# A change to a kernel

A Trainium2 kernel in Tile. Each change is traced through the code before it is run; then its result is given, and at the end why.

## The inputs

From the reference program:

~~~python
D_MODEL = 1024
BATCH = 1
SEQ = 1024
DEPTH = 1
DEC_BATCH = 8
DEC_SEQ = 4
PAST_LEN = 2048
PAGE_SIZE = 128
HEAD_DIM = 64
N_HEADS = D_MODEL // HEAD_DIM
N_CHUNK_HEADS = N_HEADS // 2
N_ATTN_HEADS = N_HEADS - N_CHUNK_HEADS
N_KV_HEADS = 2
Q_PER_KV = N_ATTN_HEADS // N_KV_HEADS
CHUNK_WIDTH = N_CHUNK_HEADS * HEAD_DIM
ATTN_WIDTH = N_ATTN_HEADS * HEAD_DIM
KV_WIDTH = N_KV_HEADS * HEAD_DIM
IN_WIDTH = 2 * CHUNK_WIDTH + ATTN_WIDTH + 2 * KV_WIDTH
SPLITS = (CHUNK_WIDTH, 2 * CHUNK_WIDTH, 2 * CHUNK_WIDTH + ATTN_WIDTH, 2 * CHUNK_WIDTH + ATTN_WIDTH + KV_WIDTH)
CHUNK = 128
WINDOW = 128
D_FF = 4 * D_MODEL
EPS = 1e-6
ATTN_SCALE = HEAD_DIM ** -0.5
kernel_name = 'hymba_chunkmlp_swa_sink_step'
_drawn_inputs = setup_inputs
def setup_inputs(seed: int = 0) -> dict:
    key = jax.random.key(seed)
    ks = jax.random.split(key, 20)
    f32 = jnp.float32
    win = min(WINDOW, PAST_LEN)
    nrm = lambda k, shape: jax.random.normal(k, shape, f32)
    return {
        'x_prompt': nrm(ks[0], (BATCH, SEQ, D_MODEL)),
        'x_sample': nrm(ks[1], (DEC_BATCH, DEC_SEQ, D_MODEL)),
        'cache_win_k': nrm(ks[2], (DEPTH, DEC_BATCH, win, N_KV_HEADS, HEAD_DIM)),
        'cache_win_v': nrm(ks[3], (DEPTH, DEC_BATCH, win, N_KV_HEADS, HEAD_DIM)),
        'w_in': nrm(ks[4], (DEPTH, D_MODEL, IN_WIDTH)) * D_MODEL ** -0.5,
        'g_pre_mix': 1.0 + 0.05 * nrm(ks[5], (DEPTH, D_MODEL)),
        'ln_v_g': 1.0 + 0.05 * nrm(ks[6], (DEPTH, CHUNK_WIDTH)),
        'ln_v_b': 0.02 * nrm(ks[7], (DEPTH, CHUNK_WIDTH)),
        'w_spatial': nrm(ks[8], (DEPTH, N_CHUNK_HEADS, CHUNK, CHUNK)) * 0.5 * CHUNK ** -0.5,
        'b_spatial': 1.0 + 0.1 * nrm(ks[9], (DEPTH, N_CHUNK_HEADS, CHUNK)),
        'attn_sinks': 0.5 * nrm(ks[10], (DEPTH, N_KV_HEADS, Q_PER_KV)),
        'g_out_chunk': 1.0 + 0.05 * nrm(ks[11], (DEPTH, CHUNK_WIDTH)),
        'g_out_attn': 1.0 + 0.05 * nrm(ks[12], (DEPTH, ATTN_WIDTH)),
        'w_o': nrm(ks[13], (DEPTH, CHUNK_WIDTH + ATTN_WIDTH, D_MODEL)) * (CHUNK_WIDTH + ATTN_WIDTH) ** -0.5,
        'g_post_mix': 1.0 + 0.05 * nrm(ks[14], (DEPTH, D_MODEL)),
        'g_pre_ffn': 1.0 + 0.05 * nrm(ks[15], (DEPTH, D_MODEL)),
        'w_up': nrm(ks[16], (DEPTH, D_MODEL, D_FF)) * D_MODEL ** -0.5,
        'w_down': nrm(ks[17], (DEPTH, D_FF, D_MODEL)) * D_FF ** -0.5,
        'g_post_ffn': 1.0 + 0.05 * nrm(ks[18], (DEPTH, D_MODEL)),
    }
def setup_inputs(seed=0):
    import zlib
    import numpy as np
    out = dict(_drawn_inputs(seed))
    spreads = {}
    factors = {'ln_v_b': 2.851}
    for name, (base, spread) in spreads.items():
        noise = np.random.default_rng([zlib.crc32(name.encode()), seed]).standard_normal(out[name].shape)
        drawn = base * np.exp(spread * noise) if base else spread * noise
        out[name] = __import__('jax').numpy.asarray(drawn.astype(out[name].dtype))
    for name, factor in factors.items():
        out[name] = (out[name] * factor).astype(out[name].dtype)
    return out
~~~

## The kernel

This version passes the check below. Parts that the changes do not touch are left out, as marked.

~~~python
from contextlib import ExitStack
import concourse.bass as bass
import concourse.tile as tile
from concourse import mybir
from concourse.masks import make_identity
from concourse._compat import with_exitstack
F32 = mybir.dt.float32
F32R = mybir.dt.float32r
BF16 = mybir.dt.bfloat16
AF = mybir.ActivationFunctionType
ALU = mybir.AluOpType
PSUM = bass.MemoryType.PSUM
DRAM = bass.MemoryType.DRAM
P = 128
D = 1024
KT = D // P
NCH = 8
S = NCH * P
NB = 8
L = 4
NS = NB * L
T = S + NS
HD = 64
NQ = 4
DFF = 4096
NFT = DFF // P
FB = 4
NFB = NFT // FB
EPS = 1e-6
GC = 0.7978845608028654
GA = 0.044715
TB = [(0, NS + 3 * P), (NS + 3 * P, 3 * P), (NS + 6 * P, 2 * P)]
TBT = [(NCH, 0, 1, 2), (3, 4, 5), (6, 7)]
GB = 4
@with_exitstack
def hymba_step(ctx: ExitStack, tc: tile.TileContext, a: dict):
    nc = tc.nc
    vec, act, pool, pe = nc.vector, nc.scalar, nc.gpsimd, nc.tensor
    def load(out, in_):
        tc.keep_in_program_order(nc.sync.dma_start(out=out, in_=in_))
    deferred = []
    def store(out, in_):
        deferred.append((out, in_))
    def flush():
        for out, in_ in deferred:
            tc.keep_in_program_order(nc.scalar.dma_start(out=out, in_=in_))
        deferred.clear()
    def mm(out, lhsT, rhs, start, stop):
        tc.keep_in_program_order(pe.matmul(out, lhsT, rhs, start=start, stop=stop))
    def transpose(out, in_, n):
        tc.keep_in_program_order(pe.transpose(out, in_, ident[:n, :n]))
    const = ctx.enter_context(tc.tile_pool(name="const", bufs=1))
    small = ctx.enter_context(tc.tile_pool(name="small", bufs=3))
    hpool = ctx.enter_context(tc.tile_pool(name="hpool", bufs=1))
    wpool = ctx.enter_context(tc.tile_pool(name="wpool", bufs=16))
    stage = ctx.enter_context(tc.tile_pool(name="stage", bufs=3))
    psum = ctx.enter_context(tc.tile_pool(name="psum", bufs=4, space=PSUM))
    dpool = ctx.enter_context(tc.tile_pool(name="dpool", bufs=1, space=DRAM))
    ident = const.tile([P, P], F32, name="ident")
    make_identity(nc, ident)
    neghalf = const.tile([P, GB], F32, name="neghalf")
    vec.memset(neghalf, -0.5)
    g_mix = const.tile([P, KT], F32, name="g_mix")
    g_out = const.tile([P, KT], F32, name="g_out")
    rstd1 = const.tile([P, NCH + 1], F32, name="rstd1")
    hT_hi = hpool.tile([P, KT, T], F32R, name="hT_hi")
    hT_lo = hpool.tile([P, KT, T], F32R, name="hT_lo")
    pcm = ExitStack()
    spool = pcm.enter_context(tc.tile_pool(name="spool", bufs=1))
    sT = spool.tile([P, KT, 2 * NS], F32R, name="sT")
    merged_d = dpool.tile([T, D], F32, name="merged_d")
    x2_d = dpool.tile([T, D], F32, name="x2_d")
    kv_d = dpool.tile([NS, 2 * P], F32, name="kv_d")
    order = [NCH] + list(range(NCH))
    def rows(t):
        return NS if t == NCH else P
    def cols(t):
        return slice(0, NS) if t == NCH else slice(NS + t * P, NS + (t + 1) * P)
    def prow(t):
# ... lines 80 to 89 stand in the diff
    def rms_scale(out, ssq, width, eps):
        ms = small.tile([P, GB], F32, name="ms")
        r, n = ssq.shape
        vec.tensor_scalar(ms[:r, :n], ssq, 1.0 / width, eps, ALU.mult, ALU.add)
        pool.tensor_tensor(out, ms[:r, :n], neghalf[:r, :n], ALU.pow)
    def rms_scale2(out, ms2):
        ms = small.tile([P, GB], F32, name="ms")
        r = ms2.shape[0]
        vec.scalar_tensor_tensor(ms[:r, 0:1], ms2[:, 0:1], EPS, ms2[:, 1:2], ALU.add, ALU.add)
        pool.tensor_tensor(out, ms[:r, 0:1], neghalf[:r, 0:1], ALU.pow)
    def raw_load(src, shape):
        raw = stage.tile([P, D], F32, name="raw")
        v = raw if len(shape) == 2 else raw.rearrange("p (a b) -> p a b", a=shape[1])
        v = v if len(shape) > 2 else v[:, :shape[1]]
        load(v, src)
        return v
    def unit():
        return wpool.tile([P, 2, 512], F32R, name="w")
    def zbank():
        return psum.tile([P, 512], F32, name="z")
    def tbank():
        return psum.tile([P, 512], F32, name="t")
    TERMS = ((0, 0), (0, 1), (1, 0))
    def gemm3(pss, lhs, rhs):
        n = len(lhs)
        for k in range(n):
            for i, (p, q) in enumerate(TERMS):
                for ps, rk in zip(pss, rhs[k]):
                    mm(ps, lhs[k][p], rk[q], k == 0 and i == 0, k == n - 1 and i == 2)
                yield
    def gemm2(pss, lhs, rhs):
        n = len(lhs)
        for k in range(n):
            for i in range(2):
                for ps, rk in zip(pss, rhs[k]):
                    mm(ps, lhs[k], rk[i], k == 0 and i == 0, k == n - 1 and i == 1)
                yield
    def gemm_x(t, pss, rhs):
        if t == NCH:
            return gemm2([ps[:2 * NS] for ps in pss], [sT[:, k] for k in range(KT)], rhs)
        c = cols(t)
        return gemm3(pss, [(hT_hi[:, k, c], hT_lo[:, k, c]) for k in range(KT)], rhs)
    def fold(t, ps):
        if t != NCH:
            return ps
        f = stage.tile([P, D], F32, name="raw")
        n = ps.shape[1]
        act.copy(f[:NS, 512:512 + n], ps[NS:2 * NS])
        vec.tensor_tensor(f[:NS, :n], ps[:NS], f[:NS, 512:512 + n], ALU.add)
        return f[:, :n]
    def run(g, n=None):
        if n is None:
            for _ in g:
                pass
        else:
            for _ in range(n):
                if next(g, g) is g:
                    return
    def chain(*gs):
        for g in gs:
            yield from g
    def hl(tile_, *idx):
# ... lines 152 to 164 stand in the diff
            load(xT[:, :, :r], a["xT_sample"] if t == NCH else a["xT_prompt"][t])
# ... lines 166 to 178 stand in the diff
            vec.tensor_scalar(rs8[:r], rs, -HD ** -0.5, None, ALU.mult)
            return rs, rs8
        wq, wkv = [], []
        def load_qkv():
            for k in range(KT):
                if k % 2 == 0:
                    raw = raw_load(a["w_qkv"][k * P:(k + 1) * P, :], [P, 768])
                else:
                    raw = sp.tile([P, NK], F32, name="sc", bufs=2)[:, 0:768]
                    load(raw, a["w_qkv"][k * P:(k + 1) * P, :])
                gain = g_mix[:, k:k + 1]
                w = unit()
                split(w[:, 0], w[:, 1], raw[:, 0:512], gain)
                wq.append(w)
                if k % 2 == 0:
                    w = unit()
                ws = slice((k % 2) * 256, (k % 2) * 256 + 256)
                w = w if k % 2 == 0 else wkv_t[-1]
                if k % 2 == 0:
                    wkv_t.append(w)
                split(w[:, 0, ws], w[:, 1, ws], raw[:, 512:768], gain)
                wkv.append((w[:, 0, ws], w[:, 1, ws]))
        wkv_t = []
        class Proj:
# ... lines 203 to 208 stand in the diff
                yield from gemm_x(self.t, [self.zq, self.zk], [[hl(wq[k]), wkv[k]] for k in range(KT)])
# ... lines 210 to 215 stand in the diff
                self.kvn = qp.tile([P, 256], F32, name="kvn")
# ... lines 217 to 222 stand in the diff
                    transpose(tq[:, j * r:(j + 1) * r], self.qn[:r, j, :], r)
                transpose(tk[:, 0:r], self.kvn[:r, 0:P], r)
                self.qT = qp.tile([P, 2, NQ * P], F32R, name="qT")
                split(self.qT[:, 0, 0:NQ * r], self.qT[:, 1, 0:NQ * r], tq[:, 0:NQ * r])
                if t < NCH:
                    split(kT_hi[:, prow(t)], kT_lo[:, prow(t)], tk[:, 0:P])
                else:
                    split(cT_hi[:, NB * P:NK], cT_lo[:, NB * P:NK], tk[:, 0:NS])
                v = self.kvn[:r, P:2 * P]
                if t < NCH:
                    self.v = qp.tile([P, 2, 2, HD], F32R, name="v", bufs=4)
                    split(self.v[:, :, 0], self.v[:, :, 1], v.rearrange("p (k d) -> p k d", k=2))
                    if t == NCH - 1:
# ... lines 236 to 242 stand in the diff
            junk = qp.tile([P, 512], BF16, name="junk", bufs=1)
            ssq = small.tile([P, 1], F32, name="ssqb")
            act.activation(junk[:r], on[:r], AF.Square, accum_out=ssq[:r])
            rb = small.tile([P, 1], F32, name="rb")
            rms_scale(rb[:r], ssq[:r], 512, EPS)
            vec.tensor_scalar(on[:r], on[:r], rb[:r], None, ALU.mult)
            store(merged_d[cols(t), 512:1024], on[:r])
        def inverse_sum(nsink, nm, lsum, n):
            e = small.tile([P, 8], F32, name="esink")
            vec.tensor_tensor(e[:, :n], nm, nsink, ALU.subtract)
            act.activation(e[:, :n], e[:, :n], AF.Exp)
            rz = small.tile([P, 8], F32, name="rz")
# ... lines 255 to 260 stand in the diff
            NK = NB * P + NS
            slope_s = sp.tile([P, 2], F32, name="slope_s")
            nsink_s = sp.tile([P, 2], F32, name="nsink_s")
            prepare(NCH)
            load_qkv()
            cur = Proj(NCH)
            prepare(0)
            cur.scales = stats(NCH)
            load(slope_s, a["slope_sample"])
            load(nsink_s, a["sink_sample"])
            load(nsink_b, a["sinks_b"])
            pool.tensor_scalar(nsink_s, nsink_s, -1.0, 0.0, ALU.mult, ALU.add)
            pool.tensor_scalar(nsink_b, nsink_b, -1.0, 0.0, ALU.mult, ALU.add)
# ... lines 274 to 283 stand in the diff
            kraw = raw_load(a["kT_cache"], [P, NB * P])
            split(cT_hi[:, 0:NB * P], cT_lo[:, 0:NB * P], kraw)
# ... lines 286 to 299 stand in the diff
            scs = [sp.tile([P, NK], F32, name="sc", bufs=2) for _ in range(2)]
            nms = [small.tile([P, 4], F32, name="m_s") for _ in range(2)]
            cuts = [(0, 512), (512, 512), (NB * P, NS)]
            for i, (c0, n) in enumerate(cuts):
                ps = [tbank() for _ in range(2)]
                gs = []
                for kv in range(2):
                    rr = slice(kv * HD, (kv + 1) * HD)
                    gs.append(gemm3([ps[kv][:, 0:n]], [(cur.qT[rr, 0, 0:qn], cur.qT[rr, 1, 0:qn])],
                                    [[(cT_hi[rr, c0:c0 + n], cT_lo[rr, c0:c0 + n])]]))
                for _ in TERMS:
                    for g in gs:
                        next(g)
                for kv in range(2):
                    vec.scalar_tensor_tensor(scs[kv][:, c0:c0 + n], dist_s[:, c0:c0 + n], slope_s[:, kv:kv + 1],
                                             ps[kv][:, 0:n], ALU.mult, ALU.add)
                    vec.tensor_reduce(nms[kv][:, i:i + 1], scs[kv][:, c0:c0 + n], mybir.AxisListType.X, ALU.min)
            run(bg, 26)
            lsums, rzs = [], []
            for kv in range(2):
                vec.tensor_copy(nms[kv][:, 3:4], nsink_s[:, kv:kv + 1])
                nm = small.tile([P, 1], F32, name="nm_s")
                vec.tensor_reduce(nm, nms[kv], mybir.AxisListType.X, ALU.min)
                lsum = small.tile([P, 1], F32, name="l_s")
                act.activation(scs[kv], scs[kv], AF.Exp, scale=-1.0, bias=nm, accum_out=lsum)
                rz = inverse_sum(nsink_s[:, kv:kv + 1], nm, lsum, 1)
                vec.tensor_scalar(scs[kv], scs[kv], rz[:, 0:1], None, ALU.mult)
            for kv in range(2):
                rr = slice(kv * HD, (kv + 1) * HD)
                pT = sp.tile([P, 2, (NB + 1) * P], F32R, name="pT")
                for b0 in range(0, NB + 1, 4):
                    nb = min(4, NB + 1 - b0)
                    kk = NS if b0 == NB else P
                    tp = tbank()
                    for b in range(b0, b0 + nb):
                        transpose(tp[:kk, (b - b0) * P:(b - b0 + 1) * P], scs[kv][:, b * P:b * P + kk], P)
                    bb = slice(b0 * P, (b0 + nb) * P)
                    split(pT[:kk, 0, bb], pT[:kk, 1, bb], tp[:kk, 0:nb * P])
# ... lines 338 to 354 stand in the diff
                    transpose(tp[:NS, j * P:(j + 1) * P], oT[:, j, :], P)
                on = qp.tile([P, 512], F32, name="on")
                vec.tensor_copy(on[:NS], tp[:NS])
                store_b(NCH, on)
            run(bg, 2)
            tail()
            tail = None
            flush()
# ... lines 363 to 401 stand in the diff
                nm = small.tile([P, 8], F32, name="m")
                lsum = small.tile([P, 8], F32, name="lsum")
                scs, lhs, rhs = [], [[], []], [[], []]
                for kv in range(2):
                    scs.append(cp.tile([P, NQ, 2 * P], F32, name="sc", bufs=3))
                for jj in range(2):
                    ps = [tbank().rearrange("p (j c) -> p j c", j=2) for _ in range(2)]
                    for j2 in range(2):
                        js = slice((2 * jj + j2) * P, (2 * jj + j2 + 1) * P)
                        gs = []
                        for kv in range(2):
                            rr = slice(kv * HD, (kv + 1) * HD)
                            gs.append(gemm3([ps[kv][:, j2, 0:nk]], [(cur.qT[rr, 0, js], cur.qT[rr, 1, js])],
                                            [[(kT_hi[rr, k0:k0 + nk], kT_lo[rr, k0:k0 + nk])]]))
                        for _ in TERMS:
                            for g in gs:
                                next(g)
                    for kv in range(2):
                        for j2 in range(2):
                            j = 2 * jj + j2
                            h = kv * NQ + j
                            vec.tensor_tensor_reduce(
                                scs[kv][:, j, 0:nk], ps[kv][:, j2, 0:nk], bias[:, h, 2 * P - nk:2 * P], 1.0,
# ... lines 425 to 434 stand in the diff
                        tp = tbank()
                        for j in range(NQ):
                            transpose(tp[:, j * P:(j + 1) * P], scs[kv][:, j, blk * P:(blk + 1) * P], P)
                        pT = cp.tile([P, 2, 512], F32R, name="pT", bufs=3)
                        split(pT[:, 0, :], pT[:, 1, :], tp)
# ... lines 440 to 462 stand in the diff
                        transpose(tp[:, j * P:(j + 1) * P], oT[:, j, :], P)
                    on = qp.tile([P, 512], F32, name="on")
                    vec.tensor_tensor(on.rearrange("p (j k d) -> p j k d", j=NQ, k=2),
                                      tp.rearrange("p (j k d) -> p j k d", j=NQ, k=2),
                                      rz.rearrange("p (k j) -> p j k", k=2).unsqueeze(3)
                                      .to_broadcast([P, NQ, 2, HD]), ALU.mult)
                    store_b(t, on)
                before = cur
            run(bg)
            tail()
# ... lines 473 to 480 stand in the diff
        load(ln_g, a["ln_g"].to_broadcast([P, 512]))
        load(ln_b, a["ln_b"].to_broadcast([P, 512]))
        bs = gp.tile([P, 8], F32, name="bs")
        bs_s = gp.tile([NS, 8], F32, name="bs_s")
        load(bs, a["bs"])
        load(bs_s, a["bs_sample"])
        load(g_out, a["g_out"])
        wsm = gp.tile([NS, 8, L], F32, name="wsm")
        load(wsm, a["wsT_sample"])
        wss = gp.tile([NS, 8, NB, L], F32, name="wss")
        pool.tensor_copy(wss, wsm.unsqueeze(2).to_broadcast([NS, 8, NB, L]))
        pool.affine_select(wss, wss, [[0, 8], [L, NB], [1, L]], ALU.is_ge, 0.0, base=0, channel_multiplier=-1)
        pool.affine_select(wss, wss, [[0, 8], [-L, NB], [0, L]], ALU.is_ge, 0.0, base=0, channel_multiplier=1)
        wss_hl = gp.tile([NS, 2, 8, NS], F32R, name="wss_hl")
        wsr = raw_load(a["wsT"], [P, 8, P])
        pool.affine_select(wsr, wsr, [[0, 8], [1, P]], ALU.is_ge, 0.0, base=0, channel_multiplier=-1)
        ws_hl = gp.tile([P, 2, 8, P], F32R, name="ws_hl")
        wo = []
        def load_wo(ks):
            for k in ks:
                raw = raw_load(a["w_o"][k * P:(k + 1) * P, :], [P, D])
                for h in range(2):
                    w = unit()
                    split(w[:, 0], w[:, 1], raw[:, h * 512:(h + 1) * 512], g_out[:, k:k + 1])
                    wo.append(w)
        def merge_load(t, p, tag):
            r = rows(t)
            mg = p.tile([P, D], F32, name=tag)
            load(mg[:r], merged_d[cols(t), :])
            return mg
        def transpose_split(hi, lo, src, r):
            for h in range(2):
                tp = tbank()
                for k in range(4):
                    transpose(tp[:, k * r:(k + 1) * r], src[:r, (4 * h + k) * P:(4 * h + k + 1) * P], r)
                split(hi[:, 4 * h:4 * h + 4, :], lo[:, 4 * h:4 * h + 4, :],
                      tp[:, 0:4 * r].rearrange("p (k c) -> p k c", k=4))
        def merge_transpose(t, mg):
            c = cols(t)
            if t == NCH:
# ... lines 521 to 533 stand in the diff
            ng, r = len(grp), rows(grp[0])
            s_hl, b_ = (wss_hl, bs_s) if ng == 1 else (ws_hl, bs)
            for g0 in range(0, 8, 2):
                ps = tbank().rearrange("p (g c d) -> p g c d", g=2, c=GB)
                for g in (g0, g0 + 1):
                    gs = slice(g * HD, (g + 1) * HD)
                    run(gemm3([ps[:r, g - g0, 0:ng, :]], [hl(s_hl, g)], [[hl(vb[:r], slice(0, ng), gs)]]))
                if bg is not None:
                    run(bg, 2)
                for g in (g0, g0 + 1):
                    gs = slice(g * HD, (g + 1) * HD)
                    vec.scalar_tensor_tensor(ub[:r, 0:ng, gs], ps[:r, g - g0, 0:ng, :], b_[:, g:g + 1],
                                             ub[:r, 0:ng, gs], ALU.add, ALU.mult)
            ssq = small.tile([P, GB], F32, name="ssqa")
            for i in range(ng):
                junk = up.tile([P, 512], BF16, name="junk", bufs=1)
                act.activation(junk[:r], ub[:r, i, :], AF.Square, accum_out=ssq[:r, i:i + 1])
            ra = small.tile([P, GB], F32, name="ra")
            rms_scale(ra[:r, :ng], ssq[:r, :ng], 512, 4.0 * EPS)
            for i in range(ng):
# ... lines 554 to 619 stand in the diff
        zo, g = proj_o(NCH)
        gate(*pending, g)
        flush()
        run(g)
    with ExitStack() as pcx:
        mp = pcx.enter_context(tc.tile_pool(name="mp", bufs=2))
        gcp = pcx.enter_context(tc.tile_pool(name="gcp", bufs=1))
        g_post = gcp.tile([P, D], F32, name="g_post")
        g_ffn = gcp.tile([P, D], F32, name="g_ffn")
        def pair(src):
            raw = raw_load(src, [P, D])
            ws = []
            for i in range(2):
                w = unit()
                split(w[:, 0], w[:, 1], raw[:, i * 512:(i + 1) * 512])
                ws.append(w.rearrange("p s (k c) -> p s k c", k=4))
            return ws
        def post(t, zo, xr):
            r = rows(t)
            c = cols(t)
            ssq2 = small.tile([P, 2], F32, name="ssqo")
            for h in range(2):
                junk = mp.tile([P, D], BF16, name="junk", bufs=1)
                act.activation(junk[:r, 0:512], zo[h][:r], AF.Square, scale=D ** -0.5, accum_out=ssq2[:r, h:h + 1])
            ro = small.tile([P, 1], F32, name="ro")
            rms_scale2(ro[:r], ssq2[:r])
            x2 = mp.tile([P, D], F32, name="x2")
            for h in range(2):
                hs = slice(h * 512, (h + 1) * 512)
                vec.scalar_tensor_tensor(x2[:r, hs], zo[h][:r], ro[:r], g_post[:r, hs], ALU.mult, ALU.mult)
            vec.tensor_tensor(x2[:r], x2[:r], xr[:r], ALU.add)
            store(x2_d[c, :], x2[:r])
            junk = mp.tile([P, D], BF16, name="junk", bufs=1)
            sx = small.tile([P, 1], F32, name="sx")
            act.activation(junk[:r], x2[:r], AF.Square, accum_out=sx[:r])
            r2 = small.tile([P, 1], F32, name="r2")
            rms_scale(r2[:r], sx[:r], D, EPS)
# ... lines 657 to 664 left out
        mg = mg1
        hns = []
        for i, t in enumerate(order):
# ... lines 668 to 670 left out
            if i > 0:
# ... lines 672 to 674 left out
                if i + 1 < len(order):
                    merge_transpose(order[i + 1], mg)
                    if i + 2 < len(order):
                        mg = merge_load(order[i + 2], mgp, "mg")
# ... lines 679 to 691 left out
    with ExitStack() as pf:
# ... lines 693 to 696 left out
        def up_part(f, ws, c0, n):
            ps = zbank()
# ... lines 699 to 704 left out
        def up_tiles(fts, ntb, first=None):
# ... lines 706 to 713 left out
        def down_one(b, fs, w, d, c0, n):
            ps = zbank()
# ... lines 716 to 721 left out
        class Finish:
# ... lines 723 to 725 left out
                self.x2 = stage.tile([P, D], F32, name="raw")
# ... lines 727 to 738 left out
            def scale(self):
# ... lines 740 to 755 left out
        for b in range(NFB):
            last = b + 1 == NFB
            nxt = [] if last else up_tiles([(b + 1) * FB], 3)
            ws = []
# ... lines 760 to 807 left out
def _layout(inp):
# ... lines 809 to 816 left out
    vc = inp["cache_win_v"][0].reshape(NB, P, P)
# ... lines 818 to 825 left out
    dist = P + q_ - k_
    ok = (dist >= 0) & (dist <= P)
    BIG = 1e30
    dist = np.where(ok, dist, BIG).astype(f32)
# ... lines 830 to 880 left out
    for i, (name, shape, _) in enumerate(_OUTS):
# ... lines 882 to 886 left out
~~~

## The check

Each version is built for the chip and then run in the instruction-level simulator with its race detector on. The run must end, and the outputs must be finite and agree with the reference within bounds. A version can fail by a data race, a semaphore race, a deadlock, NaN or inf, wrong values, a read of memory that it has not written, or a refusal by the build. The simulator fills memory that was never written with NaN and refuses most reads of bytes that still belong to an earlier tile. Tile gives a tile its slot at its first write; tiles of one tag take their slots in the order in which the code first writes them, while other ready work may be reordered; a deadlock over slots is found when the kernel is built. The race detector takes semaphore waits and drains, with what follows from them, as order. Queue order serves between TensorE's matmuls and transposes, except in the row-tile case below; on another engine it does not order a compute instruction's write after an earlier compute instruction's read, whatever the distance. It also counts as data races, when nothing orders them, two engines on one PSUM bank and 32-partition quadrant, reads included; two matmuls from different row tiles of one tiling mode into one bank and quadrant; and two Pool instructions in which different Q7 cores both read or both write the same 16 partitions, the cores being counted from each operand's start partition. A wait on an engine's compute instruction covers its earlier compute instructions. Most reads of SBUF or PSUM bytes last written under another tensor's name are refused, padding included.

## Change 1, to the kernel above

~~~diff
--- before.py
+++ after.py
@@ -80,10 +80,10 @@
         return slice(t * P, (t + 1) * P)
     def x_rows(t):
         return a["x_sample"] if t == NCH else a["x_prompt"][prow(t), :]
-    def split(hi, lo, src, scale=None):
+    def split(hi, lo, src, scale=None, pin=lambda i: i):
         if scale is None:
-            act.copy(hi, src)
-            vec.tensor_tensor(lo, src, hi.bitcast(F32), ALU.subtract)
+            pin(act.copy(hi, src))
+            pin(vec.tensor_tensor(lo, src, hi.bitcast(F32), ALU.subtract))
         else:
             act.activation(hi, src, AF.Copy, scale=scale)
             vec.scalar_tensor_tensor(lo, src, scale, hi.bitcast(F32), ALU.mult, ALU.subtract)
@@ -152,13 +152,14 @@
         return tile_[(slice(None), 0) + idx], tile_[(slice(None), 1) + idx]
     load(g_mix, a["g_mix"])
     with ExitStack() as pa:
+        kvp = pa.enter_context(tc.tile_pool(name="kvp", bufs=1))
         xp = pa.enter_context(tc.tile_pool(name="xp", bufs=2))
         qp = pa.enter_context(tc.tile_pool(name="qp", bufs=2))
-        kvp = pa.enter_context(tc.tile_pool(name="kvp", bufs=1))
         kT_hi = kvp.tile([P, S], F32R, name="kT_hi")
         kT_lo = kvp.tile([P, S], F32R, name="kT_lo")
         nsink_b = kvp.tile([P, 2, NQ], F32, name="nsink_b")
-        def prepare(t):
+        bias = kvp.tile([P, 8, 2 * P], F32, name="bias")
+        def prepare(t, pin=lambda i: i):
             r = rows(t)
             c = cols(t)
             xT = xp.tile([P, KT, P], F32, name="xT")
@@ -166,13 +167,13 @@
             if t == NCH:
                 split(sT[:, :, :NS], sT[:, :, NS:], xT[:, :, :r])
             else:
-                split(hT_hi[:, :, c], hT_lo[:, :, c], xT)
-        def stats(t):
+                split(hT_hi[:, :, c], hT_lo[:, :, c], xT, pin=pin)
+        def stats(t, pin=lambda i: i):
             r = rows(t)
             xn = stage.tile([P, D], F32, name="raw")
             load(xn[:r], x_rows(t))
             ssq = small.tile([P, 1], F32, name="ssq")
-            act.activation(xn[:r], xn[:r], AF.Square, accum_out=ssq[:r])
+            pin(act.activation(xn[:r], xn[:r], AF.Square, accum_out=ssq[:r]))
             rs = rstd1[:r, t:t + 1]
             rms_scale(rs, ssq[:r], D, EPS)
             rs8 = small.tile([P, 1], F32, name="rs8")
@@ -203,6 +204,7 @@
             def __init__(self, t):
                 self.t = t
                 self.r = rows(t)
+                self.evacuated = self.transposed = False
             def gemm(self):
                 self.zq = zbank()
                 self.zk = zbank()[:, 0:256]
@@ -210,6 +212,7 @@
             def evac(self):
                 r = self.r
                 rs, rs8 = self.scales
+                self.evacuated = True
                 zq, zk = fold(self.t, self.zq), fold(self.t, self.zk)
                 self.qn = qp.tile([P, NQ, P], F32, name="qn", bufs=1)
                 act.activation(self.qn[:r], zq[:r].rearrange("p (j c) -> p j c", j=NQ), AF.Copy, scale=rs8[:r])
@@ -217,6 +220,7 @@
                 vec.tensor_scalar(self.kvn[:r], zk[:r], rs, None, ALU.mult)
             def transposes(self):
                 r, t = self.r, self.t
+                self.transposed = True
                 tk = tbank()
                 tq = tbank()
                 for j in range(NQ):
@@ -236,7 +240,7 @@
                         store(a["win_k_prompt"], self.kvn[:, 0:P])
                         store(a["win_v_prompt"], self.kvn[:, P:2 * P])
                 else:
-                    split(vc[0:NS, NB, :, 0], vc[0:NS, NB, :, 1], v.rearrange("p (k d) -> p k d", k=2))
+                    split(vcs[2][0:NS, 0, :, 0], vcs[2][0:NS, 0, :, 1], v.rearrange("p (k d) -> p k d", k=2))
                     store(kv_d, self.kvn[0:NS])
         def store_b(t, on):
             r = rows(t)
@@ -255,6 +259,33 @@
             vec.tensor_tensor(rz[:, :n], e[:, :n], lsum, ALU.add)
             vec.reciprocal(rz[:, :n], rz[:, :n])
             return rz
+        def load_half(ws, name, k0=0, k1=KT):
+            for k in range(k0, k1, 2):
+                raw = raw_load(a[name][k * P:(k + 2) * P, :].rearrange("(k p) c -> p k c", k=2), [P, 2, 512])
+                for i in range(2):
+                    w = unit()
+                    split(w[:, 0], w[:, 1], raw[:, i], g_mix[:, k + i:k + i + 1])
+                    ws.append(w)
+        def proj_uv(t, ws):
+            z = zbank()
+            return z, gemm_x(t, [z], [[hl(w)] for w in ws])
+        projs = [Proj(t) for t in range(NCH)]
+        wv_, wu_, zvs = [], [], {}
+        def background():
+            for p in projs[1:]:
+                yield from p.gemm()
+                if p.t > 1 and not projs[p.t - 1].transposed:
+                    projs[p.t - 1].transposes()
+                p.evac()
+            for t in (NCH, 0, 1):
+                zvs[t], g = proj_uv(t, wv_)
+                yield from g
+        def reach(t):
+            while not projs[t].evacuated:
+                next(bg)
+            if not projs[t].transposed:
+                projs[t].transposes()
+        FILL = [[4,4,4,2,0]]+[[3,3,3,2,0]]*4+[[2,3,3,2,0]]+[[3,4,3,0,3]]+[[2,4,4,4,8]]
         tail = None
         with ExitStack() as ps_:
             sp = ps_.enter_context(tc.tile_pool(name="sp", bufs=1))
@@ -274,10 +305,11 @@
             run(cur.gemm())
             cT_hi = sp.tile([P, NK], F32R, name="cT_hi")
             cT_lo = sp.tile([P, NK], F32R, name="cT_lo")
-            vc = sp.tile([P, NB + 1, 2, 2, HD], F32R, name="vc")
+            vcs = [unit().rearrange("p a (b k h d) -> p (a b) k h d", b=2, k=2, h=2) for _ in range(2)]
+            vcs.append(sp.tile([P, 1, 2, 2, HD], F32R, name="vc"))
             dist_s = sp.tile([P, NK], F32, name="dist_s")
             cur.evac()
-            nxt = Proj(0)
+            nxt = projs[0]
             bg = nxt.gemm()
             run(bg, 4)
             cur.transposes()
@@ -286,14 +318,18 @@
             load(dist_s, a["dist_sample"])
             vraw = raw_load(a["v_cache"].rearrange("b c d -> c b d"), [P, NB, P])
             vraw = vraw.rearrange("p b (k d) -> p b k d", k=2)
-            split(vc[:, 0:NB, :, 0], vc[:, 0:NB, :, 1], vraw)
+            for i in range(2):
+                split(vcs[i][:, :, :, 0], vcs[i][:, :, :, 1], vraw[:, 4 * i:4 * i + 4])
             prepare(1)
             nxt.scales = stats(0)
+            dist = raw_load(a["dist_prompt"], [P, 2 * P])
+            for h in range(8):
+                pool.tensor_scalar(bias[:, h, :], dist, 2.0 ** -(h + 1), 0.0, ALU.mult, ALU.add)
             run(bg)
             nxt.evac()
-            nx2, proj2 = Proj(1), Proj(2)
-            bg = chain(nx2.gemm(), proj2.gemm())
+            projs[1].scales = stats(1)
             prepare(2)
+            bg = background()
             qn = NQ * NS
             oT = sp.tile([P, NQ, NS], F32, name="oT")
             kcnt = [P] * NB + [NS]
@@ -338,17 +374,17 @@
                 run(bg, 2)
                 po = tbank()
                 run(gemm2([po[:, 0:P]],
-                          [vc[:kcnt[b], b, kv].rearrange("p h d -> p (h d)") for b in range(NB + 1)],
+                          [vcs[b // 4][:kcnt[b], b % 4, kv].rearrange("p h d -> p (h d)") for b in range(NB + 1)],
                           [[hl(pT[:kcnt[b]], slice(b * P, (b + 1) * P))] for b in range(NB + 1)]))
                 ol = qp.tile([P, 512], BF16, name="junk", bufs=1).bitcast(F32)
                 act.copy(ol[0:HD, 0:P], po[HD:P, 0:P])
                 vec.tensor_tensor(oT[rr].rearrange("p j c -> p (j c)"), po[0:HD, 0:P], ol[0:HD, 0:P], ALU.add)
                 if kv == 0:
                     nxt.transposes()
-                    nx2.scales = stats(1)
-                    nx2.evac()
                 else:
-                    nx2.transposes()
+                    projs[2].scales = stats(2)
+                    prepare(3)
+                    reach(1)
             def tail(oT=oT):
                 tp = tbank()
                 for j in range(NQ):
@@ -363,39 +399,11 @@
             run(bg, 2)
         with ExitStack() as pc:
             cp = pc.enter_context(tc.tile_pool(name="cp", bufs=1))
-            bias = cp.tile([P, 8, 2 * P], F32, name="bias")
-            dist = raw_load(a["dist_prompt"], [P, 2 * P])
-            for h in range(8):
-                pool.tensor_scalar(bias[:, h, :], dist, 2.0 ** -(h + 1), 0.0, ALU.mult, ALU.add)
-            before, projs = None, {0: nxt, 1: nx2, 2: proj2}
-            def load_half(name):
-                ws = []
-                for k in range(0, KT, 2):
-                    raw = raw_load(a[name][k * P:(k + 2) * P, :].rearrange("(k p) c -> p k c", k=2), [P, 2, 512])
-                    for i in range(2):
-                        w = unit()
-                        split(w[:, 0], w[:, 1], raw[:, i], g_mix[:, k + i:k + i + 1])
-                        ws.append(w)
-                return ws
-            def proj_uv(t, ws):
-                z = zbank()
-                return z, gemm_x(t, [z], [[hl(w)] for w in ws])
+            before = None
             for t in range(NCH):
-                cur, nxt = projs[t], projs.get(t + 2)
-                if t + 2 < NCH:
-                    if t > 0:
-                        nxt = projs[t + 2] = Proj(t + 2)
-                        bg = nxt.gemm()
-                    nxt.scales = stats(t + 2)
-                    if t + 3 < NCH:
-                        prepare(t + 3)
-                elif t + 2 == NCH:
-                    wv_ = load_half("w_v")
-                    zv0, bg = proj_uv(NCH, wv_)
-                else:
-                    wu_ = load_half("w_u")
-                    zu0, bg = proj_uv(NCH, wu_)
+                cur = projs[t]
                 nblk = 1 if t == 0 else 2
+                F = FILL[min(t, len(FILL) - 1)]
                 k0 = (t + 1 - nblk) * P
                 nk = nblk * P
                 oT = cp.tile([P, NQ, P], F32, name="oT", bufs=1)
@@ -425,10 +433,22 @@
                                 nsink_b[:, kv, j:j + 1], ALU.add, ALU.min, nm[:, h:h + 1])
                             act.activation(scs[kv][:, j, 0:nk], scs[kv][:, j, 0:nk], AF.Exp, scale=-1.0,
                                            bias=nm[:, h:h + 1], accum_out=lsum[:, h:h + 1])
-                    run(bg, 2 if t == 0 else 2)
+                    run(bg, F[0])
+                if t + 3 < NCH:
+                    projs[t + 3].scales = stats(t + 3, tc.keep_in_program_order)
+                    if t + 4 < NCH:
+                        prepare(t + 4, tc.keep_in_program_order)
+                if t in (2, 4):
+                    load_half(wv_, "w_v", t - 2, t)
+                elif t == 5:
+                    load_half(wv_, "w_v", 4)
+                elif t == 6:
+                    load_half(wu_, "w_u", 0, 4)
+                elif t == 7:
+                    load_half(wu_, "w_u", 4)
                 if tail:
                     tail()
-                run(bg, 4 if t == 0 else 4)
+                run(bg, F[1])
                 for kv in range(2):
                     rr = slice(kv * HD, (kv + 1) * HD)
                     for blk in range(nblk):
@@ -440,23 +460,21 @@
                         v = (cur if blk == nblk - 1 else before).v
                         lhs[kv].append(v[:, kv].rearrange("p h d -> p (h d)"))
                         rhs[kv].append([hl(pT)])
-                        run(bg, 3 if t == 0 else 4)
+                        run(bg, F[2])
                 rz = inverse_sum(nsink_b.rearrange("p k j -> p (k j)"), nm, lsum, 8)
                 flush()
-                run(bg, 4 if nxt is None else None)
-                if nxt:
-                    nxt.evac()
+                run(bg, F[3])
                 for kv in range(2):
                     rr = slice(kv * HD, (kv + 1) * HD)
-                    po = zbank()
+                    po = tbank() if t in (6, 7) else zbank()
                     run(gemm2([po], lhs[kv], rhs[kv]))
                     ol = cp.tile([P, 512], F32, name="ol", bufs=2)
                     act.copy(ol[0:HD], po[HD:P])
                     vec.tensor_tensor(oT[rr].rearrange("p j c -> p (j c)"), po[0:HD], ol[0:HD], ALU.add)
-                    if kv == 0 and nxt:
-                        nxt.transposes()
-                    elif nxt is None:
-                        run(bg, 8)
+                    if kv == 0 and t + 2 < NCH:
+                        reach(t + 2)
+                    else:
+                        run(bg, F[4])
                 def tail(t=t, oT=oT, rz=rz):
                     tp = tbank()
                     for j in range(NQ):
@@ -473,8 +491,9 @@
             flush()
     with ExitStack() as pb:
         mgp = pcm.enter_context(tc.tile_pool(name="mgp", bufs=2))
+        zp = pb.enter_context(tc.tile_pool(name="zp", bufs=2))
+        gp = pb.enter_context(tc.tile_pool(name="gp", bufs=1))
         up = pb.enter_context(tc.tile_pool(name="up", bufs=2))
-        gp = pb.enter_context(tc.tile_pool(name="gp", bufs=1))
         ubp = pb.enter_context(tc.tile_pool(name="ubp", bufs=2))
         ln_g = gp.tile([P, 512], F32, name="ln_g")
         ln_b = gp.tile([P, 512], F32, name="ln_b")
@@ -521,13 +540,15 @@
                 transpose_split(sT[:, :, :NS], sT[:, :, NS:], mg, NS)
             else:
                 transpose_split(hT_hi[:, :, c], hT_lo[:, :, c], mg, P)
-        def gelu2(out, ps, rs, r):
-            z = up.tile([P, 512], F32, name="z")
-            act.activation(z[:r], ps[:r], AF.Copy, scale=rs)
-            w = up.tile([P, 512], F32, name="gw")
-            act.activation(w[:r], ps[:r], AF.Square, scale=rs)
-            vec.tensor_scalar(w[:r], w[:r], GA, 1.0, ALU.mult, ALU.add)
-            vec.tensor_tensor(w[:r], w[:r], z[:r], ALU.mult)
+        rstd1g = gp.tile([P, NCH + 1], F32, name="rstd1g")
+        vec.tensor_scalar(rstd1g, rstd1, GA ** 0.5, None, ALU.mult)
+        def gelu2(out, ps, t):
+            r = rows(t)
+            z = zp.tile([P, 512], F32, name="z")
+            act.activation(z[:r], ps[:r], AF.Copy, scale=rstd1[:r, t:t + 1])
+            w = zp.tile([P, 512], F32, name="gw")
+            act.activation(w[:r], ps[:r], AF.Square, scale=rstd1g[:r, t:t + 1])
+            vec.scalar_tensor_tensor(w[:r], w[:r], 1.0, z[:r], ALU.add, ALU.mult)
             act.activation(w[:r], w[:r], AF.Tanh, scale=GC)
             vec.scalar_tensor_tensor(out, w[:r], 1.0, z[:r], ALU.add, ALU.mult)
         def gate(grp, ub, vb, bg=None):
@@ -554,66 +575,74 @@
                 vec.tensor_scalar(ub[:r, i, :], ub[:r, i, :], ra[:r, i:i + 1], None, ALU.mult)
             rng = slice(cols(grp[0]).start, cols(grp[-1]).stop)
             store(merged_d[rng, 0:512].rearrange("(i p) c -> p i c", i=ng), ub[:r])
-        groups = [[NCH]] + [list(range(g0, g0 + GB)) for g0 in range(0, NCH, GB)]
-        pending = None
-        for gi, grp in enumerate(groups):
-            ng = len(grp)
-            ub = (up if ng == 1 else ubp).tile([P, ng, 512], F32, name="ub%d" % ng, bufs=1 if ng == 1 else 2)
-            vb = up.tile([P, 2, ng, 512], F32R, name="vb%d" % ng, bufs=1)
-            if gi == 2:
-                mg = merge_load(NCH, mgp, "mg")
-            for i, t in enumerate(grp):
-                r = rows(t)
-                if t == NCH:
-                    zv = fold(NCH, zv0)
-                else:
-                    zv, g = proj_uv(t, wv_)
-                    run(g)
-                flush()
-                if pending and gi == 2:
-                    gate(*pending)
-                    pending = None
-                vn = up.tile([P, 512], F32, name="vn")
-                gelu2(vn[:r], zv, rstd1[:r, t:t + 1], r)
-                st = small.tile([P, 6], F32, name="st")
-                vec.bn_stats(st[:r], vn[:r])
-                mv = small.tile([P, 2], F32, name="mv")
-                vec.bn_aggr(mv[:r], st[:r])
-                rv = small.tile([P, 1], F32, name="rv")
-                rms_scale(rv[:r], mv[:r, 1:2], 1.0, 4.0 * EPS)
-                vec.tensor_scalar(vn[:r], vn[:r], mv[:r, 0:1], rv[:r], ALU.subtract, ALU.mult)
-                vec.tensor_tensor(vn[:r], vn[:r], ln_g[:r], ALU.mult)
-                vec.tensor_tensor(vn[:r], vn[:r], ln_b[:r], ALU.add)
-                if t == NCH:
-                    store(a["chunk_v_sample"], vn[:r])
-                elif t == NCH - 1:
-                    store(a["chunk_v_prompt"], vn[:r])
-                split(vb[:r, 0, i, :], vb[:r, 1, i, :], vn[:r])
-            if gi == 0:
-                split(wss_hl[:, 0], wss_hl[:, 1], wss.rearrange("p g b l -> p g (b l)"))
-                split(ws_hl[:, 0], ws_hl[:, 1], wsr)
-            if gi == 2:
-                load_wo(range(0, 4))
-                mg0 = merge_load(0, mgp, "mg")
-            for i, t in enumerate(grp):
-                r = rows(t)
-                if t == NCH:
-                    zu = fold(NCH, zu0)
-                else:
-                    zu, g = proj_uv(t, wu_)
-                    run(g)
-                flush()
-                if pending:
-                    gate(*pending)
-                    pending = None
-                if t == NCH - 2:
-                    merge_transpose(NCH, mg)
-                    merge_transpose(0, mg0)
-                    mg1 = merge_load(1, mgp, "mg")
-                gelu2(ub[:r, i, :], zu, rstd1[:r, t:t + 1], r)
-                if t == NCH - 1:
-                    load_wo(range(4, KT))
-            pending = (grp, ub, vb)
+        def v_part(t, vb, i):
+            r = rows(t)
+            if t not in zvs:
+                zvs[t], g = proj_uv(t, wv_)
+                run(g)
+            flush()
+            yield
+            vn = up.tile([P, 512], F32, name="vn")
+            gelu2(vn[:r], fold(t, zvs[t]), t)
+            st = small.tile([P, 6], F32, name="st")
+            vec.bn_stats(st[:r], vn[:r])
+            mv = small.tile([P, 2], F32, name="mv")
+            vec.bn_aggr(mv[:r], st[:r])
+            rv = small.tile([P, 1], F32, name="rv")
+            rms_scale(rv[:r], mv[:r, 1:2], 1.0, 4.0 * EPS)
+            vec.scalar_tensor_tensor(vn[:r], vn[:r], mv[:r, 0:1], ln_g[:r], ALU.subtract, ALU.mult)
+            vec.scalar_tensor_tensor(vn[:r], vn[:r], rv[:r], ln_b[:r], ALU.mult, ALU.add)
+            if t == NCH:
+                store(a["chunk_v_sample"], vn[:r])
+            elif t == NCH - 1:
+                store(a["chunk_v_prompt"], vn[:r])
+            split(vb[:r, 0, i, :], vb[:r, 1, i, :], vn[:r])
+            yield
+        def u_part(t, ub, i):
+            r = rows(t)
+            zu, g = proj_uv(t, wu_)
+            run(g)
+            flush()
+            yield
+            gelu2(ub[:r, i, :], fold(t, zu), t)
+            yield
+        def part(p, between=None):
+            next(p)
+            if between:
+                between()
+            next(p)
+        def group_tiles(pool_, ng, bufs):
+            ub = pool_.tile([P, ng, 512], F32, name="ub%d" % ng, bufs=bufs)
+            return ub, up.tile([P, 2, ng, 512], F32R, name="vb%d" % ng, bufs=1)
+        def early_mt():
+            merge_transpose(NCH, mg)
+            merge_transpose(0, mg0)
+        first, second = list(range(GB)), list(range(GB, NCH))
+        ub_s, vb_s = group_tiles(up, 1, 1)
+        ub, vb = group_tiles(ubp, GB, 2)
+        part(v_part(NCH, vb_s, 0))
+        for i, t in enumerate(first):
+            part(v_part(t, vb, i))
+            if i == 2:
+                split(wss_hl[:, 0], wss_hl[:, 1], wss.rearrange("p g b l -> p g (b l)"),
+                      pin=tc.keep_in_program_order)
+                split(ws_hl[:, 0], ws_hl[:, 1], wsr, pin=tc.keep_in_program_order)
+        part(u_part(NCH, ub_s, 0))
+        for i, t in enumerate(first):
+            part(u_part(t, ub, i), (lambda: gate([NCH], ub_s, vb_s)) if i == 3 else None)
+        mg = merge_load(NCH, mgp, "mg")
+        pending = (first, ub, vb)
+        ub, vb = group_tiles(ubp, GB, 2)
+        for i, t in enumerate(second):
+            part(v_part(t, vb, i), (lambda: gate(*pending)) if i == 0 else None)
+        load_wo(range(0, 4))
+        mg0 = merge_load(0, mgp, "mg")
+        for i, t in enumerate(second):
+            part(u_part(t, ub, i), early_mt if t == NCH - 2 else None)
+            if t == NCH - 2:
+                mg1 = merge_load(1, mgp, "mg")
+        load_wo(range(4, KT))
+        pending = (second, ub, vb)
         def proj_o(t):
             zo = [zbank() for _ in range(2)]
             return zo, gemm_x(t, zo, [[hl(wo[2 * k]), hl(wo[2 * k + 1])] for k in range(KT)])
~~~

### Trace

1. The diff, in order.
- `split` gets a `pin` argument.
- `kvp` opens first and gains `bias`, 8*256*4 = 8192 B.
- `prepare` and `stats` accept `pin`.
- `Proj` gains the flags `evacuated` and `transposed`.
- `vc` (9216 B) becomes two `unit()` tiles of tag "w" plus a 1024 B tile in `sp`.
- The sample phase fills from `background()`, and `bias` is built there.
- The prompt loop takes counts from `F`. Weight halves load at t = 2, 4, 5, 6, 7, and `po` is a `tbank` for t = 6, 7.
- In `pb`, `zp` is new and `rstd1g` [P, NCH+1] is computed from `rstd1`. `gelu2` is rewritten.
- The group loop becomes `v_part`, `u_part` and `part`.

2. Space. In the sample phase `sp` drops 9216 - 1024 = 8192 B and `kvp` gains 8192 B, so the sum is equal. In the prompt phase `bias` only moves from `cp` to `kvp`. In `pb` the tiles z and gw move from `up` to `zp`, and `rstd1g` adds 36 B before padding. Nothing grows materially.

3. The view of `vcs`. A unit is [P, 2, 512]. With b=2, k=2, h=2, d=64, (a b) gives 4 blocks of 256 elements. Blocks 0..7 lie in `vcs[b // 4]` at `b % 4`, and block 8 is `vcs[2]` index 0, rows 0:32, read with `kcnt` = NS. Writers: `vraw[:, 4*i:4*i+4]` and the split in `transposes`. All bytes read are written.

4. Does `background` evacuate a projection before its scales exist? A prompt gemm yields 8*3 = 24 times, so Proj p evacuates at call 24p+1.
- Sample calls: 26, 2, 2, 2, 2 = 34. Proj 1 evacuates at call 25, and `projs[1].scales = stats(1)` precedes it.
- t=0: 8 → 42, 4 → 46, 8 → 54, 2 → 56. Proj 2 evacuates at 49, with scales set at kv=1 of the sample. Proj 3's gemm follows `prepare(3)`.
- t=1: 62, 65, 77, 79. Proj 3 evacuates at 73, with scales from t=0; tile 4 was prepared at t=0.
- t=2 ends at 102, t=3 at 125, t=4 at 148. Evacuations fall at 97, 121 and 145, each after its `stats`.
- t=5: 152, 155, 167, 169. Proj 7 evacuates at 169, and `reach(7)` then transposes it.
Every scale is present.

5. Is there a deadlock on qn, bufs=1? Call 25 writes `projs[1].qn` in code before `nxt.transposes()` of Proj 0, because the guard is `p.t > 1`. The write waits for Proj 0's transposes. On TensorE the instructions ahead of those are Proj 2's first matmuls, the score transposes and the `po` products. Proj 2 takes the z banks left by Proj 0 while Proj 1 holds two, so 4 of 4 are in use. The rest use tag t. None needs Proj 1's qn. Its kvn slot also comes free with Proj 0's transposes. The wait ends. Later evacuations follow a `reach` that transposed the previous projection.

6. Tag w, 16 slots. QKV takes 8 + 4 = 12, `vcs` 2, and t=2 takes 2, making 16. The t=4 pair takes the slots of `vcs`, dead after the sample. The four at t=5 need QKV slots. By call 152 Proj 7 has completed k=0 and k=1, which frees wq[0], wkv(0,1) and wq[1]. The fourth needs wq[2], freed by call 153 in `run(bg, F[1])`. Nothing on TensorE up to that call reads the new weights. Call 169 builds its list from `wv_`, which holds 2+2+4 = 8 tiles. The t=6 and t=7 loads take the other 8 slots: wv 8 + wu 8 = 16. The first `load_wo` follows the last v part.

7. z banks late. `zvs` holds NCH, 0 and 1, three banks. At t=5 the two `po` tiles join only `zvs[NCH]`. At t=6, 7 `po` is a `tbank`. Calls 169..184, 185..208 and 209..232 cover the three. After t=6 the count is 175, 179, 191, 197; t=7 gives 201, 205, 221, 225 and then exhausts the generator, and `run` tolerates that. In `pb`, `v_part(NCH)` folds and frees its bank before tile 2 takes one.

8. `gelu2` algebra. Square with scale rs*sqrt(GA) gives GA*z²; plus 1, times z, is the old expression. LayerNorm: (vn - mean)*g, then *rv + b, equals the old order of products. The operands are one tensor in PSUM at most and [P,1] scalars, legal for these engines.

9. `rstd1g`: who writes what it reads? The line is `vec.tensor_scalar(rstd1g, rstd1, GA ** 0.5, None, ALU.mult)` over the whole [128, 9] tile. The only writer of `rstd1` is `stats`: `rs = rstd1[:r, t:t + 1]`, then `rms_scale(rs, ssq[:r], D, EPS)`. For t = 0..7, r = 128, so columns 0..7 are full. For t = NCH, `rows` returns NS = 32, so column 8 holds partitions 0..31 only.

10. Is there a fill for column 8, partitions 32..127? The printed setup allocates `rstd1` from `const` right after `g_mix` and `g_out`. The memset next to it is of `neghalf` alone. No printed line clears `rstd1`, and no other call writes it. The old `gelu2` took `rstd1[:r, t:t + 1]`, so those 96 words were never read before. `const` has bufs=1 and is the first pool, so the bytes have no earlier tile either. VectorE works on each partition lane, and the instruction names all 128. It therefore reads 96 words that nothing wrote, which the simulator holds as NaN.

11. Does the NaN spread? Later reads are `rstd1g[:r, t:t + 1]` with r = 32 for NCH, so outputs would stay finite. The read itself is nevertheless of unwritten memory, on every schedule, and the check fails on such a read.

12. Remaining places. `wsr` holds one of three raw slots until i == 2, and the other two serve `fold`, so this closes. The pinned splits of `wss_hl` and `ws_hl` come before the first `gate`. `mg` is bound before `early_mt` runs, and `mg0` likewise.

13. Weighing. Slot counts, banks and scale order close. The one fault left is the full-tile read of `rstd1` in step 9, certain on every order. The forecast is a refusal or report of an unwritten read at `rstd1g`, with a report worded as NaN on the way as the nearest alternative.

Verdict before the run: it reads memory that it has not written, or goes out of bounds (chance of passing: 6 in 100).

### Result

The version read memory that it had not written, or went out of bounds.

~~~text
RuntimeError: Attempt to read data for sbuf tensor rstd1_84 (id: 10) accessed memory that's partially uninitialized
~~~

## Trying a fix

Steps 9 and 10 found it: `rstd1_84` is `rstd1`, whose column 8 lacks partitions 32..127. Only written parts should be scaled. Separately, `gate([NCH], ub_s, vb_s)` defers its store past tile 3's `flush()`, so `merge_load(NCH, mgp, "mg")` reads unwritten `merged_d`; a flush must precede it.

~~~diff
--- before.py
+++ after.py
@@ -542,5 +542,6 @@
                 transpose_split(hT_hi[:, :, c], hT_lo[:, :, c], mg, P)
         rstd1g = gp.tile([P, NCH + 1], F32, name="rstd1g")
-        vec.tensor_scalar(rstd1g, rstd1, GA ** 0.5, None, ALU.mult)
+        vec.tensor_scalar(rstd1g[:, 0:NCH], rstd1[:, 0:NCH], GA ** 0.5, None, ALU.mult)
+        vec.tensor_scalar(rstd1g[:NS, NCH:NCH + 1], rstd1[:NS, NCH:NCH + 1], GA ** 0.5, None, ALU.mult)
         def gelu2(out, ps, t):
             r = rows(t)
@@ -631,4 +632,5 @@
         for i, t in enumerate(first):
             part(u_part(t, ub, i), (lambda: gate([NCH], ub_s, vb_s)) if i == 3 else None)
+        flush()
         mg = merge_load(NCH, mgp, "mg")
         pending = (first, ub, vb)
~~~

The two scalings read exactly what `stats` writes, columns 0..7 in full and column 8 on 32 partitions, and `gelu2` reads no more. The added flush puts the store of the sample's gated rows before their load. No tile or bank is added. The store waits only for the gate's own work, so no wait cycle is expected. Slots and z banks rest on the earlier count and remain the main risk. Chance of passing: 77 in 100.

The patched version passed the check.

The patched version passed; it was not run on a chip. The two hunks ran together, so the added `flush()` was not proven alone. The patch cures both reads and gives up no part of the change. The forecast's "waits only for the gate's own work" is false: stores are pinned on ScalarE, so this one also follows earlier work there. Loading `mg` beside `mg0`, after later flushes, would also serve.

## Why change 1 failed

The deciding rule is the check's: a VectorE read may cover only written bytes, used later or not. Before the change, `[:r]` on every use kept to them. On a chip this read would do no harm: VectorE's partition lanes are independent, and later uses stop at `r`.

For the second fault, a DRAM load is ordered only after stores already issued, and `store` merely lists one. That would harm a chip, since `mg` is transposed into `sT` for the sample output.

The trace in hindsight. Steps 9 and 10 decided the first fault, and they hold.

Step 13 is false: "The one fault left is the full-tile read". The deferred `merged_d` store was a second, missed by step 12, which checked only that "`mg` is bound before `early_mt` runs". The patched version lacks it, though no run showed it alone.

Step 5 holds in "Its kvn slot also comes free with Proj 0's transposes": kvn has 2 slots, and NCH's stays taken until its `kv_d` store. That store is issued only by the `flush()` after `tail()` at the end of the sample phase, later in code than call 25.

The other counts hold: 34 sample calls, 169, 232 and 16 w slots. The patched version's pass settles the deadlock doubts for the check.

To carry over. When a per-tile `[:r]` read is replaced by one operation over the whole statistics tile, compare its rows with the writers' rows for the short tile. Where stores are deferred and work is reordered, find the flush between each store and the load of the same DRAM rows.
